# A change to a kernel

A Trainium2 kernel in raw Bass for eight cores. Each change is traced through the code before it is run; then its result is given, and at the end why.

## The inputs

From the reference program:

~~~python
D_MODEL = 1024
BATCH = 32
SEQ = 2048
DEPTH = 1
DEC_BATCH = 32
DEC_SEQ = 32
PAST_LEN = 4096
CHUNK = 64
D_MIX = D_MODEL
D_LRU = D_MIX // 2
D_CONV = D_MIX - D_LRU
LRU_HEADS = 8
LRU_HEAD_DIM = D_LRU // LRU_HEADS
LRU_CONV_W = 4
LRU_C = 8.0
CM_KERNEL = 31
D_FF = ((8 * D_MODEL // 3 + 127) // 128) * 128
N_MOD = 9
EPS = 1e-6
ADA_SCALE = 0.02
kernel_name = "hybrid_rglru_conformer_stream_step"
def setup_inputs(seed: int = 0) -> dict:
    key = jax.random.key(seed)
    ks = jax.random.split(key, 40)
    def nrm(k, shape, scale):
        return jax.random.normal(k, shape, jnp.float32) * scale
    def gain(k, shape):
        return 1.0 + 0.1 * jax.random.normal(k, shape, jnp.float32)
    u = jax.random.uniform(ks[21], (DEPTH, D_LRU), jnp.float32, minval=0.9, maxval=0.999)
    a_base = u ** (1.0 / LRU_C)
    lru_lambda = jnp.log(a_base) - jnp.log1p(-a_base)
    return {
        "x_prompt": nrm(ks[0], (BATCH, SEQ, D_MODEL), 1.0),
        "x_sample": nrm(ks[1], (DEC_BATCH, DEC_SEQ, D_MODEL), 1.0),
        "state_lru_h": nrm(ks[2], (DEPTH, DEC_BATCH, D_LRU), 0.5),
        "state_lru_conv": nrm(ks[3], (DEPTH, DEC_BATCH, LRU_CONV_W - 1, D_LRU), 1.0),
        "state_cm_conv": nrm(ks[4], (DEPTH, DEC_BATCH, CM_KERNEL - 1, D_CONV), 1.0),
        "c_prompt": nrm(ks[5], (BATCH, D_MODEL), 1.0),
        "c_sample": nrm(ks[6], (DEC_BATCH, D_MODEL), 1.0),
        "w_ada": nrm(ks[7], (DEPTH, D_MODEL, N_MOD * D_MODEL), ADA_SCALE),
        "b_ada": nrm(ks[8], (DEPTH, N_MOD * D_MODEL), 0.01),
        "ffn1_g": gain(ks[9], (DEPTH, D_MODEL)),
        "ffn1_wg": nrm(ks[10], (DEPTH, D_MODEL, D_FF), D_MODEL ** -0.5),
        "ffn1_wu": nrm(ks[11], (DEPTH, D_MODEL, D_FF), D_MODEL ** -0.5),
        "ffn1_wd": nrm(ks[12], (DEPTH, D_FF, D_MODEL), D_FF ** -0.5),
        "mix_g": gain(ks[13], (DEPTH, D_MODEL)),
        "w_in": nrm(ks[14], (DEPTH, D_MODEL, 2 * D_LRU + 2 * D_CONV), D_MODEL ** -0.5),
        "lru_conv_w": nrm(ks[15], (DEPTH, LRU_CONV_W, D_LRU), LRU_CONV_W ** -0.5),
        "lru_conv_b": nrm(ks[16], (DEPTH, D_LRU), 0.01),
        "lru_wa": nrm(ks[17], (DEPTH, LRU_HEADS, LRU_HEAD_DIM, LRU_HEAD_DIM), LRU_HEAD_DIM ** -0.5),
        "lru_ba": nrm(ks[18], (DEPTH, D_LRU), 0.01),
        "lru_wx": nrm(ks[19], (DEPTH, LRU_HEADS, LRU_HEAD_DIM, LRU_HEAD_DIM), LRU_HEAD_DIM ** -0.5),
        "lru_bx": nrm(ks[20], (DEPTH, D_LRU), 0.01),
        "lru_lambda": lru_lambda,
        "cm_dw_w": nrm(ks[22], (DEPTH, CM_KERNEL, D_CONV), CM_KERNEL ** -0.5),
        "cm_dw_b": nrm(ks[23], (DEPTH, D_CONV), 0.01),
        "cm_ln_g": gain(ks[24], (DEPTH, D_CONV)),
        "cm_ln_b": nrm(ks[25], (DEPTH, D_CONV), 0.01),
        "out_g_lru": gain(ks[26], (DEPTH, D_LRU)),
        "out_g_conv": gain(ks[27], (DEPTH, D_CONV)),
        "w_out": nrm(ks[28], (DEPTH, D_MIX, D_MODEL), D_MIX ** -0.5),
        "ffn2_g": gain(ks[29], (DEPTH, D_MODEL)),
        "ffn2_wg": nrm(ks[30], (DEPTH, D_MODEL, D_FF), D_MODEL ** -0.5),
        "ffn2_wu": nrm(ks[31], (DEPTH, D_MODEL, D_FF), D_MODEL ** -0.5),
        "ffn2_wd": nrm(ks[32], (DEPTH, D_FF, D_MODEL), D_FF ** -0.5),
        "final_g": gain(ks[33], (D_MODEL,)),
    }
~~~

## The kernel

This version passes the check below. Parts that the changes do not touch are left out, as marked.

~~~python
import contextlib
import numpy as np
import concourse.bass as bass
import concourse.mybir as mybir
from concourse.bass_utils import run_bass_kernel_spmd
F32 = mybir.dt.float32
BF16 = mybir.dt.bfloat16
AF = mybir.ActivationFunctionType
ALU = mybir.AluOpType
NCORES = 8
D = 1024
DFF = 2816
NJ = DFF // 128
DL = 512
SEQ = 2048
DSEQ = 32
NPT = 4 * SEQ
NST = 4 * DSEQ
NTOK = NPT + NST
NSEQ = 8
EPS = 1e-6
NT = 512
COLS = ([(0, 0, SEQ)] + [(4 + q, SEQ + DSEQ * q, SEQ + DSEQ * (q + 1)) for q in range(4)]
        + [(i, NST + SEQ * i, NST + SEQ * (i + 1)) for i in range(1, 4)])
SMALL = 4480
def _tiles(p):
    r = []
    c = 0
    for n in [(512, 256, 256, 384, 384, 384), (256, 512, 512, 512, 384)][p] + (512,) * 12:
        r.append((c, n))
        c += n
    return r
class Heap:
    @staticmethod
    def push(h, x):
        h.append(x)
        i = len(h) - 1
        while i and h[i] < h[(i - 1) >> 1]:
            p = (i - 1) >> 1
            h[i], h[p] = h[p], h[i]
            i = p
    @staticmethod
    def pop(h):
        last = h.pop()
        if not h:
            return last
        top = h[0]
        i, n = 0, len(h)
        while True:
            c = 2 * i + 1
            if c >= n:
                break
            if c + 1 < n and h[c + 1] < h[c]:
                c += 1
            if not h[c] < last:
                break
            h[i] = h[c]
            i = c
        h[i] = last
        return top
class _FakeIns:
    def then_inc(self, *a, **k):
        return self
class _FakeEng:
    def __init__(self):
        self.rec = []
    def __getattr__(self, name):
        def f(*a, **kw):
            self.rec.append((name, a, kw))
            return _FakeIns()
        return f
def _esz(ap):
    return 2 if ap.dtype == BF16 else 4
def _free(ap):
    n = 1
    for d in ap.shape[1:]:
        n *= int(d)
    return n
# ... lines 79 to 81 left out
    def __init__(self, pool):
        self.pool = pool
        self.b = None
        self.uses = 0
    def __getitem__(self, ix):
        if Bank.probe is not None:
            Bank.probe.add(self)
            return Bank.tensors[3][ix]
        return Bank.tensors[self.b][ix]
class Prog:
    ENGS = ('pe', 'act', 'dve', 'pool', 'sp')
    TBL = {AF.Sqrt: ('sqrt_and_others',), AF.Silu: ('silu_and_others',),
# ... lines 94 to 96 left out
    WINDOW = 900
    NSEM = {'sp': 64, 'pool': 24}
    def __init__(self, nc):
        self.nc = nc
        self.ops = []
        self.track = {}
        self.base = nc.sbuf_base + 31 & ~31
        self.banks = {}
        self.untracked = set()
        self.coll = None
        self.free = {'m': [3, 4, 5], 's': [6]}
    def sb(self, name, shape, dt, off):
        return self.nc.alloc_sbuf_tensor_at(name, list(shape), dt, offset=self.base + off)
    def bytes_of(self, ap):
# ... lines 111 to 144 left out
    def tokens(self, aps):
        d = {}
        for ap in aps:
            if ap.tensor.name not in self.untracked:
                toks, m = self.bytes_of(ap)
                for t in toks:
                    d[t] = d.get(t, 0) | m
        return d.items()
    @staticmethod
    def quad(p0, n):
        m = 0
        for q in range(p0 // 32, (p0 + n - 1) // 32 + 1):
            m |= 1 << q
        return m
    def add(self, eng, fn, grp=None, cost=None, lat=None, bat=None, dly=0.0, rd=(), wr=(), aft=()):
        if self.coll is not None:
            Bank.probe = set()
# ... lines 162 to 219 left out
        ops.append(dict(eng=eng, fn=fn, deps=deps, dma=dma, grp=grp, cost=cost or c, lat=lat or l, tbl=tbl, bat=bat, dly=dly))
        return idx
    def fits_banks(self, entry):
        need = [b.pool for b in entry[3] if b.b is None]
        return all(need.count(x) <= len(self.free[x]) for x in need)
    def put(self, entry):
        eng, fn, kw, bs = entry
        for b in bs:
            if b.b is None:
                b.b = self.free[b.pool].pop(0)
        self.add(eng, fn, **kw)
        for b in bs:
            b.uses -= 1
            if not b.uses:
                self.free[b.pool].append(b.b)
# ... lines 235 to 298 left out
        def ready(i):
            Heap.push(later[ops[i]['eng']], (rt[i], i))
# ... lines 301 to 303 left out
        left = n
# ... lines 305 to 377 left out
    def fits(o, tbl):
        return o['tbl'] is None or tbl in o['tbl']
    def emit(self, stack):
# ... lines 381 to 383 left out
        E = self.ENGS
# ... lines 385 to 451 left out
        esem = {e: stack.enter_context(nc.semaphore("s_" + e)) for e in E}
        dsem = {s: stack.enter_context(nc.semaphore("d_%s%d" % s)) for s in sorted(dcnt)}
# ... lines 454 to 474 left out
        def _(e):
            run('pe', e)
        @block.scalar
        def _(e):
            run('act', e)
        @block.vector
        def _(e):
            run('dve', e)
        @block.gpsimd
        def _(e):
            run('pool', e)
        @block.sync
        def _(e):
            run('sp', e)
def build_program():
    nc = bass.Bass("TRN2", target_bir_lowering=False)
    S = Prog(nc)
    es = contextlib.ExitStack()
    def din(name, shape):
        a = nc.dram_tensor(name, list(shape), F32, kind="ExternalInput").ap()
        S.untracked.add(a.tensor.name)
        return a
    def dout(name, shape):
        a = nc.dram_tensor(name, list(shape), F32, kind="ExternalOutput").ap()
        S.untracked.add(a.tensor.name)
        return a
    def dint(name, shape, dt=F32):
        return nc.dram_tensor(name, list(shape), dt, kind="Internal").ap()
# ... lines 503 to 519 left out
    o_cm = dout("o_cm", [128, 4 * NSEQ * 30])
    def segs_of(c0, n):
        r = []
        c = c0
        while c < c0 + n:
            s, lo, hi = next(x for x in COLS if x[1] <= c < x[2])
            e = min(hi, c0 + n)
            r.append((s, c - c0, e - c, c - lo))
            c = e
        return r
    FA, FB = _tiles(0), _tiles(1)
    NF = len(FB)
    NA = len(FA)
    MIX = []
    home = []
    for t, (c0, n) in enumerate(FB):
        for i in range(0, n, 256):
            MIX.append((c0 + i, min(256, n - i)))
            home.append((t, i))
    x1d = dint("x1", [128, 8 * NTOK]).rearrange("p (k n) -> p k n", k=8)
    hmd = dint("hm", [128, 8 * NTOK], BF16).rearrange("p (k n) -> p k n", k=8)
    S.untracked |= {x1d.tensor.name, hmd.tensor.name}
    xdk = xd.rearrange("p (k n) -> p k n", k=8)
    ydk = yd.rearrange("p (k n) -> p k n", k=8)
    def blocks(name, c0, n):
        return [(name, b) for b in range(c0 // 128, (c0 + n) // 128)]
    wguB = dint("wguB", [NJ, 128, 2 * 8 * 128], BF16)
    wddB = dint("wddB", [8, 128, NJ * 128], BF16)
    winB = dint("winB", [16, 128, 8 * 128], BF16)
    woutB = dint("woutB", [128, 8 * D], BF16)
    cud = [dint("cu_%d" % s, [128, 4, 31 + (SEQ if s < 4 else DSEQ)], BF16) for s in range(NSEQ)]
    PS = [es.enter_context(nc.psum_tensor("ps%d" % i, [128, 512], F32)) for i in range(8)]
    for i in range(8):
        S.banks[PS[i].name] = i
    so = [0]
    def small(name, shape, dt):
        n = int(np.prod(shape[1:])) * (2 if dt == BF16 else 4)
        o = so[0]
        so[0] += (n + 31) & ~31
        assert so[0] <= SMALL, so[0]
        return S.sb(name, shape, dt, o)
    AB_A = small("AB_A", [128, 3, 8, NSEQ], F32)
    AB_B = small("AB_B", [128, 3, 8, NSEQ], F32)
    AB_G = small("AB_G", [128, 3, 8, NSEQ], F32)
# ... lines 564 to 573 left out
    LCH = small("LCH", [128, 4, 16], F32)
# ... lines 575 to 581 left out
    class Lay:
        def __init__(self, off):
            self.off = off
        def __call__(self, name, shape, dt):
            n = int(np.prod(shape[1:])) * (2 if dt == BF16 else 4)
            o = self.off
            self.off += (n + 63) & ~63
            assert S.base + W0 + self.off <= nc.sbuf_usable_end, (name, self.off)
            return S.sb(name, shape, dt, W0 + o)
    def kn(ap, n):
        return ap.rearrange("p (k n) -> p k n", n=n)
    def mod_kind(kk, slab, bank, aft=()):
        k3, role = kk // 3, kk % 3
        W, K = (512, 8) if kk < 3 else (128, 4)
# ... lines 596 to 602 left out
                def mm(e, g=g, sl=sl, k0=k0):
                    for c in range(W // 128):
                        ch = g * (W // 128) + c
                        for k in range(K):
                            r = e.matmul(PS[bank][:, ch * 8:ch * 8 + 8], lhsT=sl[:, k, c * 128:(c + 1) * 128],
                                         rhs=cT[:, k0 + k, :], start=(k0 + k == 0), stop=(k0 + k == 7))
                    return r
                S.add('pe', mm)
        src = PS[bank][:, 0:64].rearrange("p (k s) -> p k s", s=8)
        bias = badT[:, kk * 8:kk * 8 + 8].unsqueeze(2).to_broadcast([128, 8, 8])
# ... lines 613 to 620 left out
    def rstd(out, ps, n):
        bid[0] += 1
        b = bid[0]
        S.add('act', lambda e: e.activation(out=out, in_=ps() if callable(ps) else ps, func=AF.Ln, scale=1.0 / n, bias=epsc[:, 0:1]), bat=b)
        S.add('act', lambda e: e.activation(out=out, in_=out, func=AF.Exp, scale=-0.5), bat=b)
    def hprime(out, x, rs, k3, k, segs):
        for (s, o, n, _) in segs:
            S.add('dve', lambda e, s=s, o=o, n=n: e.scalar_tensor_tensor(
                out=out[:, o:o + n], in0=x[:, o:o + n], scalar=AB_A[:, k3, k, s:s + 1], in1=rs[:, o:o + n],
                op0=ALU.mult, op1=ALU.mult))
        for (s, o, n, _) in segs:
            S.add('dve', lambda e, s=s, o=o, n=n: e.tensor_scalar(
                out=out[:, o:o + n], in0=out[:, o:o + n], scalar1=AB_B[:, k3, k, s:s + 1], scalar2=None, op0=ALU.add))
    def resid(x, ps, k3, k, segs):
        for (s, o, n, _) in segs:
            S.add('dve', lambda e, s=s, o=o, n=n: e.scalar_tensor_tensor(
                out=x[:, o:o + n], in0=(ps() if callable(ps) else ps)[:, o:o + n], scalar=AB_G[:, k3, k, s:s + 1], in1=x[:, o:o + n],
                op0=ALU.mult, op1=ALU.add))
    def mmg(out, pairs, start=True, stop=True):
        def f(e):
            o = out() if callable(out) else out
            for i, (l, r) in enumerate(pairs):
                x = e.matmul(o, lhsT=l, rhs=r, start=start and i == 0, stop=stop and i == len(pairs) - 1)
            return x
        S.add('pe', f)
    LA = Lay(0)
# ... lines 647 to 651 left out
    XO = LA.off
    XA = [LA("XA%d" % i, [128, 8, NT], F32) for i in range(2)]
# ... lines 654 to 657 left out
    SQ = W0 + LA.off - 2048 - 3072
# ... lines 659 to 661 left out
    XU = W0 + XO + 16384 + 8192
    XB = S.sb("XB", [128, 8, 256], F32, XU - 8192)
    XC = S.sb("XC", [128, 8, 256], F32, XU)
# ... lines 665 to 671 left out
    CMH = S.sb("CMH", [128, 4, 120], F32, stg)
    CMB = S.sb("CMB", [128, 4, 4, 31], BF16, stg + 1920)
    CMZ = S.sb("CMZ", [128, 4, 31], BF16, stg + 1920 + 1024)
    def xbuf(t):
        return (XA[0], XB, XC)[t] if t < 3 else XA[(t + 1) % 2]
    def hbuf(t):
        return (hT1, hTs, hTr)[t] if t < 3 else hT1
    def rsof(t):
        return rsB if t == 2 else rs1
    def loadx(t):
        c0, n = FA[t]
        for q in range(4):
            S.add('sp', lambda e, q=q: e.dma_start(out=xbuf(t)[:, 2 * q:2 * q + 2, 0:n], in_=xdk[:, 2 * q:2 * q + 2, c0:c0 + n]))
    def sumsq(x, k, n, bank, acc, tmp, hi, lo):
        q = tmp[k % len(tmp)] if k else acc
        S.add('act', lambda e: e.activation(out=q[:, 0:n], in_=x, func=AF.Square))
        if k:
            S.add('dve', lambda e: e.tensor_tensor(out=acc[:, 0:n], in0=acc[:, 0:n], in1=q[:, 0:n], op=ALU.add))
        if k == 7:
            twosum(acc[:, 0:n], hi[:, 0:n], lo[:, 0:n], lambda: bank[:, 0:n])
    def twosum(acc, hi, lo, out):
        S.add('dve', lambda e: e.tensor_copy(out=hi, in_=acc))
        S.add('dve', lambda e: e.tensor_tensor(out=lo, in0=acc, in1=hi, op=ALU.subtract))
        mmg(out, [(ones[:], hi), (ones[:], lo)])
    def stats1(t):
        n = FA[t][1]
        for k in range(8):
            if t == 2:
                sumsq(XC[:, k, :], k, n, PS[6], rsB, [tqB], hiB, loB)
            else:
                sumsq(xbuf(t)[:, k, 0:n], k, n, PS[6], rs1, tq0 if t == 0 else tq1, sq1[2], sq1[1])
        rstd(rsof(t)[:, 0:n], PS[6][:, 0:n], D)
    def hp1(t):
        h = hbuf(t)
        for k in range(8):
            hprime(h[:, k], xbuf(t)[:, k], rsof(t), 0, k, segs_of(*FA[t]))
    def hm1(t):
        c0, n = FA[t]
        rstd(rs1[:, 0:n], PS[7][:, 0:n], D)
        for k in range(8):
            st = sq1[k % 3]
            hprime(st, xbuf(t)[:, k], rs1, 1, k, segs_of(c0, n))
            S.add('sp', lambda e, k=k, st=st: e.dma_start(out=hmd[:, k, c0:c0 + n], in_=st[:, 0:n]),
                  wr=blocks('hm', c0, n), grp=('hm', t))
    nb = [0]
    def bank1():
        nb[0] += 1
        return PS[nb[0] % 5]
    def gu1(t, j, h, a):
        nt = FA[t][1]
        pg, pu = bank1(), bank1()
        if t == 0 and j < 2:
            return [(pg, pu)]
        mmg(pg[:, 0:nt], [(Wgu[:, j, 0, k, :], h[:, k, 0:nt]) for k in range(8)])
        mmg(pu[:, 0:nt], [(Wgu[:, j, 1, k, :], h[:, k, 0:nt]) for k in range(8)])
        glu1(t, j, pg, pu, a)
    def glu1(t, j, pg, pu, a):
        nt = FA[t][1]
        sj = sg1[j % 2]
        S.add('act', lambda e: e.activation(out=sj[:, 0:nt], in_=pg[:, 0:nt], func=AF.Silu))
        S.add('dve', lambda e: e.tensor_tensor(out=a, in0=pu[:, 0:nt], in1=sj[:, 0:nt], op=ALU.mult))
    def down1(t, m, a, p=None):
        c0, nt = FA[t]
        X = xbuf(t)
        p = p or bank1()
        mmg(p[:, 0:nt], [(Wd[:, m, j, :], a(j)) for j in range(11)], True, False)
        mmg(p[:, 0:nt], [(Wd[:, m, j, :], a(j)) for j in range(11, NJ)], False, True)
        resid(X[:, m], p, 0, m, segs_of(c0, nt))
        sumsq(X[:, m, 0:nt], m, nt, PS[7], rs1, tq1, sq1[2], sq1[1])
        if m % 4 == 3:
            S.add('sp', lambda e: e.dma_start(out=x1d[:, m - 3:m + 1, c0:c0 + nt], in_=X[:, m - 3:m + 1, 0:nt]),
                  wr=blocks('x1', c0, nt), grp=('x1', t))
    def aT(t):
        nt = FA[t][1]
        return lambda j: aT1[:, j, 0:nt]
    def wguload(g):
        S.add('pool', lambda e: e.dma_start(out=Wgu[:, 2 * g:2 * g + 2],
                                            in_=wgu[0][g].rearrange("p (j u k n) -> p j u k n", j=2, u=2, k=8)))
# ... lines 750 to 799 left out
    for t in range(2, NA):
        c0, nt = FA[t]
        for kk in kinds.get(t, ()):
            mod_kind(kk, slab1, 5)
        if t == 4:
            S.add('sp', lambda e: e.dma_start(out=V5T[:], in_=v5d.rearrange("p (c v) -> p c v", c=4)))
            S.add('sp', lambda e: e.dma_start(out=LCH[:], in_=lchd.rearrange("p (c v) -> p c v", c=4)))
            for a in range(2):
                S.add('dve', lambda e, a=a: e.tensor_scalar(out=der[:, :, a], in0=V5T[:, :, 5 + a], scalar1=0.5, scalar2=None, op0=ALU.mult))
            S.add('act', lambda e: e.activation(out=der[:, :, 2], in_=V5T[:, :, 7], func=AF.Exp, scale=-1.0), bat='d')
            S.add('act', lambda e: e.activation(out=der[:, :, 2], in_=der[:, :, 2], func=AF.Ln, bias=epsc[:, 1:2]), bat='d')
            S.add('dve', lambda e: e.tensor_scalar(out=der[:, :, 3], in0=der[:, :, 2], scalar1=-4.0, scalar2=None, op0=ALU.mult))
            S.add('dve', lambda e: e.tensor_scalar(out=der[:, :, 2], in0=der[:, :, 2], scalar1=-8.0, scalar2=None, op0=ALU.mult))
        if t == NA - 1:
            S.add('sp', lambda e: e.dma_start(out=CMH[:], in_=cmhd.rearrange("p (c v) -> p c v", c=4)))
            S.add('pool', lambda e: e.memset(CMZ[:], 0.0))
            S.add('pool', lambda e: e.memset(CMB[:], 0.0))
            S.add('pool', lambda e: e.tensor_scalar(
                out=CMB[:, :, :, 1:31], in0=CMH[:].rearrange("p c (q v) -> p c q v", q=4), scalar1=2.0, scalar2=0.0,
                op0=ALU.mult, op1=ALU.add))
            for s in range(4):
                S.add('sp', lambda e, s=s: e.dma_start(out=cud[s][:, :, 0:31], in_=CMZ[:]))
                S.add('sp', lambda e, s=s: e.dma_start(out=cud[4 + s][:, :, 0:31], in_=CMB[:, :, s, :]))
        for j in range(NJ):
            if j == 2:
                hm1(t - 1 if t > 2 else 0)
            if j == 3 and t + 1 < NA:
                loadx(t + 1)
            if j == 12 and t + 1 < NA:
                stats1(t + 1)
            gu1(t, j, hbuf(t), aT1[:, j, 0:nt])
            if j % 6 == 5 and casts:
                o, i = casts.pop()
                S.add('pool', lambda e, o=o, i=i: e.dma_start(out=o, in_=i), aft=(len(S.ops) - 1,))
        if t + 1 < NA:
# ... lines 835 to 840 left out
    S.coll = None
    assert not casts, len(casts)
    LB = Lay(0)
# ... lines 844 to 846 left out
    MN = 256
    hTm = [LB("hTm%d" % i, [128, 8, MN], BF16) for i in range(2)]
    lx = LB("LX", [128, 4, 272], F32)
    BA = LB("BA", [128, 4, MN], F32)
    YL = LB("YL", [128, 4, MN], BF16)
    TR = LB("TR", [128, 4, MN], F32)
    TI = LB("TI", [128, 4, MN], F32)
    GL = LB("GL", [128, 4, MN], F32)
    U = LB("U", [128, 4, MN], BF16)
    tC = LB("tC", [128, 2, MN], F32)
    fb = LB("fb", [128, 2, MN], F32)
    stk = [LB("stk%d" % i, [128, 4, MN + 28], BF16) for i in range(2)]
    V = LB("V", [128, 4, MN], F32)
    assert LB.off <= 90112, LB.off
    fa = LB("fa", [128, 2, MN], F32)
    RS = [LB("RS%d" % i, [128, MN], F32) for i in range(3)]
    MT = LB("MT", [128, 8, MN], BF16)
    hb = [MT[:, 4 + i] for i in range(2)]
    CMO = [LB("CMO%d" % i, [128, 4, 30], F32) for i in range(2)]
    LHO = LB("LHO", [128, 4, 8], F32)
    Wout = LB("Wout", [128, 8, D], BF16)
    NGU, NDN = 6, 3
# ... lines 869 to 872 left out
    X2 = [LB("X2_%d" % i, [128, 8, NT], F32) for i in range(2)]
# ... lines 874 to 883 left out
    S.coll = tail
    for h in range(2):
        S.add('sp', lambda e, h=h: e.dma_start(out=Wout[:, 4 * h:4 * h + 4, :], in_=kn(woutB[:, h * 4096:(h + 1) * 4096], D)))
    S.coll = None
    def vs(c, i):
        return V5T[:, c, i:i + 1]
    nf = [0]
    kc = [0]
    Bank.tensors = PS
    def bankm():
        return Bank('m')
    def bankf():
        nf[0] += 1
        return PS[(0, 1, 2, 7)[nf[0] % 4]]
    def pair(p, nt):
        return p[:].rearrange("p (c n) -> p c n", c=2)[:, :, 0:nt]
    def mixer(i):
        c0, nt = MIX[i]
        t, off = home[i]
        segs = segs_of(c0, nt)
        hm = hTm[i % 2]
        lo = []
        w = 0
        for (s, o, n, b) in segs:
            lo.append(w)
            w += 3 + n
        pl = MIX[i - 1][1] if i else 0
        A = S.coll = []
        S.add('sp', lambda e: e.dma_start(out=hm[:, :, 0:nt], in_=hmd[:, :, c0:c0 + nt]), rd=blocks('hm', c0, nt))
        def ends(s, o, n, b):
            return s >= 4 or b + n == SEQ
        def zmm(p, m, col):
            mmg(lambda: p[:, col:col + nt], [(Win[:, m, k, :], hm[:, k, 0:nt]) for k in range(8)])
        def fold(q, out):
            S.add('dve', lambda e: e.tensor_tensor(out=fb[:, :, 0:nt], in0=q[:, 0:2, 0:nt], in1=q[:, 2:4, 0:nt], op=ALU.add))
            S.add('dve', lambda e: e.tensor_tensor(out=out[:, 0:nt], in0=fb[:, 0, 0:nt], in1=fb[:, 1, 0:nt], op=ALU.add))
        def foldsq(V, out):
            for z, T in ((0, fa), (2, fb)):
                S.add('act', lambda e, z=z, T=T: e.activation(out=T[:, :, 0:nt], in_=V[:, z:z + 2, 0:nt], func=AF.Square))
            S.add('dve', lambda e: e.tensor_tensor(out=fa[:, :, 0:nt], in0=fa[:, :, 0:nt], in1=fb[:, :, 0:nt], op=ALU.add))
            S.add('dve', lambda e: e.tensor_tensor(out=out[:, 0:nt], in0=fa[:, 0, 0:nt], in1=fa[:, 1, 0:nt], op=ALU.add))
        La = S.coll = []
        for (s, o, n, b), w in zip(segs, lo):
            if s >= 4:
                S.add('pool', lambda e, w=w, q=s - 4: e.tensor_copy(out=lx[:, :, w:w + 3], in_=LCH[:, :, 3 * q:3 * q + 3]))
            elif b == 0:
                S.add('pool', lambda e, w=w: e.memset(lx[:, :, w:w + 3], 0.0))
            else:
                S.add('pool', lambda e, w=w: e.tensor_copy(out=lx[:, :, w:w + 3], in_=lx[:, :, pl:pl + 3]))
        for h in range(2):
            p = bankm()
            for c in (2 * h, 2 * h + 1):
                zmm(p, c, 256 * (c % 2))
            for (s, o, n, b), w in zip(segs, lo):
                S.add('act', lambda e, p=p, h=h, o=o, n=n, w=w: e.activation(
                    out=lx[:, 2 * h:2 * h + 2, w + 3:w + 3 + n], in_=pair(p, nt)[:, :, o:o + n], func=AF.Copy))
            for c in (2 * h, 2 * h + 1):
                runs = [(BA[:, c, o:o + n], [lx[:, c, w + k:w + k + n] for k in range(4)]) for (s, o, n, b), w in zip(segs[:1], lo)]
                if len(segs) > 1:
                    o, w = segs[1][1], lo[1]
                    runs.append((BA[:, c, o:o + NST].rearrange("p (q n) -> p q n", q=4),
                                 [lx[:, c, w:w + 4 * 35].rearrange("p (q n) -> p q n", q=4)[:, :, k:k + DSEQ] for k in range(4)]))
                for y, xk in runs:
                    S.add('dve', lambda e, c=c, y=y, xk=xk: e.tensor_scalar(
                        out=y, in0=xk[0], scalar1=vs(c, 0), scalar2=vs(c, 4), op0=ALU.mult, op1=ALU.add))
                    for k in range(1, 4):
                        S.add('dve', lambda e, c=c, y=y, xk=xk, k=k: e.scalar_tensor_tensor(
                            out=y, in0=xk[k], scalar=vs(c, k), in1=y, op0=ALU.mult, op1=ALU.add))
            S.add('act', lambda e, h=h: e.activation(out=YL[:, 2 * h:2 * h + 2, 0:nt], in_=BA[:, 2 * h:2 * h + 2, 0:nt], func=AF.Copy))
            for a, T in ((0, TR), (1, TI)):
                p = bankm()
                for c in (2 * h, 2 * h + 1):
                    mmg(lambda p=p, c=c: p[:, 256 * (c % 2):256 * (c % 2) + nt], [(Wab[:, a, c, :], YL[:, c, 0:nt])])
                for c in (2 * h, 2 * h + 1):
                    S.add('act', lambda e, p=p, a=a, c=c, T=T: e.activation(
                        out=T[:, c, 0:nt], in_=p[:, 256 * (c % 2):256 * (c % 2) + nt], func=AF.Tanh, scale=0.5, bias=der[:, c, a:a + 1]))
            S.add('dve', lambda e, h=h: e.scalar_tensor_tensor(
# ... lines 961 to 966 left out
        Lb = S.coll = []
# ... lines 968 to 1003 left out
        for c in range(4):
            S.add('dve', lambda e, c=c: e.scalar_tensor_tensor(
                out=MT[:, c, 0:nt], in0=GL[:, c, 0:nt], scalar=vs(c, 42), in1=RS[0][:, 0:nt], op0=ALU.mult, op1=ALU.mult))
        S.coll = A
        for h in range(2):
            pa, pv = bankm(), bankm()
            for c in (2 * h, 2 * h + 1):
                zmm(pa, 12 + c, 256 * (c % 2))
            for c in (2 * h, 2 * h + 1):
                zmm(pv, 8 + c, 256 * (c % 2))
            S.add('act', lambda e, pa=pa: e.activation(out=tC[:, :, 0:nt], in_=pair(pa, nt), func=AF.Tanh, scale=0.5))
            S.add('dve', lambda e, h=h, pv=pv: e.scalar_tensor_tensor(
                out=U[:, 2 * h:2 * h + 2, 0:nt], in0=tC[:, :, 0:nt], scalar=1.0, in1=pair(pv, nt), op0=ALU.add, op1=ALU.mult))
            for (s, o, n, b) in segs:
                S.add('sp', lambda e, h=h, s=s, o=o, n=n, b=b: e.dma_start(
                    out=cud[s][:, 2 * h:2 * h + 2, 31 + b:31 + b + n], in_=U[:, 2 * h:2 * h + 2, o:o + n]))
                if ends(s, o, n, b):
                    S.add('dve', lambda e, h=h, pv=pv, s=s, o=o, n=n: e.scalar_tensor_tensor(
                        out=CMO[s % 2][:, 2 * h:2 * h + 2, :], in0=tC[:, :, o + n - 30:o + n], scalar=1.0,
                        in1=pair(pv, nt)[:, :, o + n - 30:o + n], op0=ALU.add, op1=ALU.mult))
                    S.add('dve', lambda e, h=h, s=s: e.tensor_scalar(
                        out=CMO[s % 2][:, 2 * h:2 * h + 2, :], in0=CMO[s % 2][:, 2 * h:2 * h + 2, :], scalar1=0.5, scalar2=None, op0=ALU.mult))
                    S.add('sp', lambda e, h=h, s=s: e.dma_start(
                        out=o_cm.rearrange("p (c v) -> p c v", c=4)[:, 2 * h:2 * h + 2, 30 * s:30 * s + 30],
                        in_=CMO[s % 2][:, 2 * h:2 * h + 2, :]))
        Cb = S.coll = []
        for c in range(4):
            if len(segs) > 1 or c % 2 == 0:
                p = bankm()
            for gi, (sg, col) in enumerate([(segs, 256 * (c % 2))] if len(segs) == 1 else [(segs[:1], 0), (segs[1:], 256)]):
                sk = stk[kc[0] % 2]
                kc[0] += 1
                cw = [o - sg[0][1] + 28 * j for j, (s, o, n, b) in enumerate(sg)]
                tot = cw[-1] + sg[-1][2]
                for r in range(4):
                    for (s, o, n, b), w in zip(sg, cw):
                        S.add('sp', lambda e, c=c, r=r, s=s, n=n, b=b, w=w, sk=sk: e.dma_start(
                            out=sk[32 * r:32 * r + 32, :, w:w + n + 28],
                            in_=cud[s].rearrange("(q h) c l -> h q c l", q=4)[:, :, c, b + r:b + r + n + 28]), grp=('k', i, c, gi))
                def conv(e, c=c, p=p, col=col, sk=sk, tot=tot):
                    for m in range(8):
                        for q in range(4):
                            x = e.matmul(p[32 * q:32 * q + 32, col:col + tot], lhsT=Dst[:, 4 * c + q, m, :],
                                         rhs=sk[:, q, 4 * m:4 * m + tot], start=(m == 0), stop=(m == 7))
                    return x
                S.add('pe', conv)
                for (s, o, n, b), w in zip(sg, cw):
                    S.add('act', lambda e, c=c, p=p, col=col, o=o, n=n, w=w: e.activation(
                        out=V[:, c, o:o + n], in_=p[:, col + w:col + w + n], func=AF.Identity, scale=0.5, bias=vs(c, 39)))
        z2 = Bank('s')
        fold(V, hb[0])
        foldsq(V, hb[1])
        mmg(lambda: z2[:, 0:nt], [(ones[:], hb[0][:, 0:nt])])
        mmg(lambda: z2[:, 256:256 + nt], [(ones[:], hb[1][:, 0:nt])])
        S.add('act', lambda e: e.activation(out=RS[1][:, 0:nt], in_=z2[:, 0:nt], func=AF.Copy, scale=1.0 / DL))
        S.add('dve', lambda e: e.tensor_tensor(out=RS[2][:, 0:nt], in0=RS[1][:, 0:nt], in1=RS[1][:, 0:nt], op=ALU.mult))
        S.add('dve', lambda e: e.scalar_tensor_tensor(out=RS[2][:, 0:nt], in0=z2[:, 256:256 + nt], scalar=1.0 / DL,
                                                      in1=RS[2][:, 0:nt], op0=ALU.mult, op1=ALU.subtract))
        rstd(RS[2][:, 0:nt], RS[2][:, 0:nt], 1)
        def bc(x):
            return x[:, 0:nt].unsqueeze(1).to_broadcast([128, 4, nt])
        S.add('pool', lambda e: e.tensor_tensor(out=V[:, :, 0:nt], in0=V[:, :, 0:nt], in1=bc(RS[1]), op=ALU.subtract))
        S.add('dve', lambda e: e.tensor_tensor(out=V[:, :, 0:nt], in0=V[:, :, 0:nt], in1=bc(RS[2]), op=ALU.mult))
        for c in range(4):
            S.add('act', lambda e, c=c: e.activation(out=V[:, c, 0:nt], in_=V[:, c, 0:nt], func=AF.Silu, scale=vs(c, 40), bias=vs(c, 41)))
        z3 = Bank('s')
        foldsq(V, hb[0])
        mmg(lambda: z3[:, 0:nt], [(ones[:], hb[0][:, 0:nt])])
        rstd(RS[1][:, 0:nt], lambda: z3[:, 0:nt], DL)
        for c in range(4):
            S.add('dve', lambda e, c=c: e.scalar_tensor_tensor(
                out=MT[:, 4 + c, 0:nt], in0=V[:, c, 0:nt], scalar=vs(c, 43), in1=RS[1][:, 0:nt], op0=ALU.mult, op1=ALU.mult))
        E = S.coll = []
        S.add('sp', lambda e: e.dma_start(out=X2[t % 2][:, :, off:off + nt], in_=x1d[:, :, c0:c0 + nt]), rd=blocks('x1', c0, nt))
        X = X2[t % 2]
        z4 = Bank('s')
        for h in range(4):
            p = bankm()
            for m in (2 * h, 2 * h + 1):
                mmg(lambda p=p, m=m: p[:, 256 * (m % 2):256 * (m % 2) + nt],
                    [(Wout[:, k, m * 128:(m + 1) * 128], MT[:, k, 0:nt]) for k in range(8)])
            for m in (2 * h, 2 * h + 1):
                resid(X[:, m, off:off + nt], lambda p=p, m=m: p[:, 256 * (m % 2):256 * (m % 2) + nt], 1, m, segs)
            q = fb if h else fa
            S.add('act', lambda e, h=h, q=q: e.activation(out=q[:, :, 0:nt], in_=X[:, 2 * h:2 * h + 2, off:off + nt], func=AF.Square))
            if h:
                S.add('dve', lambda e: e.tensor_tensor(out=fa[:, :, 0:nt], in0=fa[:, :, 0:nt], in1=fb[:, :, 0:nt], op=ALU.add))
        S.add('dve', lambda e: e.tensor_tensor(out=rsX[:, off:off + nt], in0=fa[:, 0, 0:nt], in1=fa[:, 1, 0:nt], op=ALU.add))
        twosum(rsX[:, off:off + nt], hb[0][:, 0:nt], hb[1][:, 0:nt], lambda: z4[:, 0:nt])
        rstd(rsX[:, off:off + nt], lambda: z4[:, 0:nt], D)
        S.coll = None
        return A, La, Lb, Cb, E
    fdone = [0]
    class Step:
        def __init__(self, lists):
            self.lists = [x for x in lists if x]
            self.at = [0] * len(self.lists)
            self.n = sum(map(len, self.lists))
        def step(self):
            c = [(self.at[k] / len(x), k) for k, x in enumerate(self.lists)
                 if self.at[k] < len(x) and S.fits_banks(x[self.at[k]])]
            if not c:
                return False
            k = min(c)[1]
            S.put(self.lists[k][self.at[k]])
            self.at[k] += 1
            return True
        def left(self):
            return self.n - sum(self.at)
    def hp2(t, off, n):
        S.coll = r = []
        for k in range(8):
            hprime(hT2[:, k, off:off + n], X2[t % 2][:, k, off:off + n], rsX[:, off:off + n], 2, k, segs_of(FB[t][0] + off, n))
        S.coll = None
        return r
    ng = [0]
    nd = [0]
    def ffn2(t):
        c0, nt = FB[t]
        segs = segs_of(c0, nt)
        X = X2[t % 2]
        S.coll = r = []
        for j in range(NJ):
            pp = []
            for u in range(2):
                w = rgu[ng[0] % NGU]
                ng[0] += 1
                S.add('sp', lambda e, j=j, u=u, w=w: e.dma_start(out=w[:], in_=kn(wguB[j][:, u * 1024:(u + 1) * 1024], 128)))
                p = bankf()
                pp.append(p)
                mmg(p[:, 0:nt], [(w[:, k, :], hT2[:, k, 0:nt]) for k in range(8)])
            sj = sg2[j % 2]
            S.add('act', lambda e, p=pp[0], sj=sj: e.activation(out=sj[:, 0:nt], in_=p[:, 0:nt], func=AF.Silu))
            S.add('dve', lambda e, j=j, p=pp[1], sj=sj: e.tensor_tensor(
                out=aT2[:, j, 0:nt], in0=p[:, 0:nt], in1=sj[:, 0:nt], op=ALU.mult))
        S.coll = r2 = []
        zz = Bank('s')
        for m in range(8):
            p = bankf()
            for h in range(2):
                w = rdn[nd[0] % NDN]
                nd[0] += 1
                S.add('sp', lambda e, m=m, h=h, w=w: e.dma_start(out=w[:], in_=kn(wddB[m][:, h * 1408:(h + 1) * 1408], 128)))
                mmg(p[:, 0:nt], [(w[:, j, :], aT2[:, 11 * h + j, 0:nt]) for j in range(11)], h == 0, h == 1)
            resid(X[:, m], p, 2, m, segs)
            sumsq(X[:, m, 0:nt], m, nt, zz, rsY, tq2, sq2[0], sq2[1])
        rstd(rsY[:, 0:nt], lambda: zz[:, 0:nt], D)
        for m in range(8):
            S.add('dve', lambda e, m=m: e.scalar_tensor_tensor(
                out=X[:, m, 0:nt], in0=X[:, m, 0:nt], scalar=fgT[:, m:m + 1], in1=rsY[:, 0:nt], op0=ALU.mult, op1=ALU.mult))
            if m % 4 == 3:
                S.add('sp', lambda e, m=m: e.dma_start(out=ydk[:, m - 3:m + 1, c0:c0 + nt],
                                                       in_=X[:, m - 3:m + 1, 0:nt]))
        S.coll = None
        return r, r2
    mixes = [[i for i in range(len(MIX)) if home[i][0] == t] for t in range(NF)]
    mp = [mixer(i) for i in range(len(MIX))] + [((), (), (), (), ())]
    mx = []
    for i in range(len(MIX)):
        A1, La1 = mp[i + 1][0], mp[i + 1][1]
        Lb, Cb, E = mp[i][2:]
        mx.append(([Step([Lb, Cb, A1]), Step([E, La1])], home[i][0], home[i][1], MIX[i][1]))
    front = [Step([mp[0][0], mp[0][1]])]
    mdone = [0]
    pend = []
    def mstep():
        g = mx[mdone[0]]
        q = front[0] if front else g[0][0] if g[0][0].left() else g[0][1]
        if q is g[0][1] and fdone[0] < g[1] - 1:
            return False
        if not q.step():
            return False
        if front and not front[0].left():
            front.pop()
        if not g[0][1].left():
            mdone[0] += 1
            pend.append(hp2(*g[1:]))
        return True
    def mpos():
        if mdone[0] == len(mx):
            return mdone[0]
        a, b = mx[mdone[0]][0]
        return mdone[0] + 1 - (a.left() + b.left()) / (a.n + b.n)
    KNOT = 0.15
    X0 = [FB[t][1] for t in range(NF)]
# ... lines 1189 to 1195 left out
    def target(x):
        for (xa, ma), (xb, mb) in zip(knots, knots[1:]):
            if x <= xb:
                return ma + (mb - ma) * (x - xa) / (xb - xa)
        return len(mx)
    def follow(ops, xa, xb):
        for i, o in enumerate(ops):
            x = xa + (xb - xa) * i / len(ops)
            while mdone[0] < len(mx) and mpos() < target(x):
                if not mstep():
                    break
            while not S.fits_banks(o):
                assert mstep()
            S.put(o)
    n0 = sum(q.n for g in mx[:len(mixes[0])] for q in g[0]) + front[0].n
    it = 0
    k = 0
    while mdone[0] < len(mixes[0]):
        assert mstep()
        k += 1
        while it < len(tail) and it * n0 < 3 * k * len(tail) and S.fits_banks(tail[it]):
            S.put(tail[it])
            it += 1
    for o in tail[it:]:
        S.put(o)
    for t in range(NF):
        r, r2 = ffn2(t)
        for h in pend:
            for o in h:
                S.put(o)
        pend.clear()
        xa = sum(X0[:t])
        xb = xa + X0[t]
# ... lines 1229 to 1236 left out
        fdone[0] = t + 1
# ... lines 1238 to 1243 left out
    def gu(g, u):
        a = np.stack([f(g)[0].reshape(8, 128, NJ, 128), f(u)[0].reshape(8, 128, NJ, 128)])
        return np.ascontiguousarray(
            a.reshape(2, 8, 128, NJ // 2, 2, 128).transpose(3, 2, 4, 0, 1, 5)).reshape(NJ // 2, 128, 4096)
    def down(w):
        return np.ascontiguousarray(f(w)[0].reshape(NJ, 128, 4, 2, 128).transpose(2, 1, 3, 0, 4)).reshape(4, 128, 2 * NJ * 128)
    def chan(a):
        r = a.shape[0]
        return np.ascontiguousarray(a.reshape(r, 4, 128).transpose(2, 1, 0)).reshape(128, 4 * r)
# ... lines 1253 to 1301 left out
def kernel(**inputs):
# ... lines 1303 to 1305 left out
    R = res.results
    def back(r, name, n):
        return r[name].reshape(128, 4, NSEQ, n).transpose(2, 3, 1, 0).reshape(NSEQ, n, DL)
# ... lines 1309 to 1321 left out
~~~

## The check

Each version is built for the chip and then run in the instruction-level simulator with its race detector on. The run must end, and the outputs must be finite and agree with the reference within bounds. A version can fail by a data race, a semaphore race, a deadlock, NaN or inf, wrong values, a read of memory that it has not written, or a refusal by the build. The simulator fills memory that was never written with NaN and refuses most reads of bytes that still belong to an earlier tile.

## Change 1, to the kernel above

~~~diff
--- before.py
+++ after.py
@@ -547,7 +547,8 @@
     wddB = dint("wddB", [8, 128, NJ * 128], BF16)
     winB = dint("winB", [16, 128, 8 * 128], BF16)
     woutB = dint("woutB", [128, 8 * D], BF16)
-    cud = [dint("cu_%d" % s, [128, 4, 31 + (SEQ if s < 4 else DSEQ)], BF16) for s in range(NSEQ)]
+    cud = [dint("cu_%d" % s, [128, 4, 31 + SEQ], BF16) for s in range(4)]
+    cus = dint("cu_s", [128, 4, 4 * 63], BF16)
     PS = [es.enter_context(nc.psum_tensor("ps%d" % i, [128, 512], F32)) for i in range(8)]
     for i in range(8):
         S.banks[PS[i].name] = i
@@ -819,7 +820,7 @@
                 op0=ALU.mult, op1=ALU.add))
             for s in range(4):
                 S.add('sp', lambda e, s=s: e.dma_start(out=cud[s][:, :, 0:31], in_=CMZ[:]))
-                S.add('sp', lambda e, s=s: e.dma_start(out=cud[4 + s][:, :, 0:31], in_=CMB[:, :, s, :]))
+                S.add('sp', lambda e, s=s: e.dma_start(out=cus[:, s].rearrange("p (q l) -> p q l", q=4)[:, :, 0:31], in_=CMB[:, s]))
         for j in range(NJ):
             if j == 2:
                 hm1(t - 1 if t > 2 else 0)
@@ -902,6 +903,8 @@
         t, off = home[i]
         segs = segs_of(c0, nt)
         hm = hTm[i % 2]
+        sample = segs[0][0] >= 4
+        assert sample or len(segs) == 1
         lo = []
         w = 0
         for (s, o, n, b) in segs:
@@ -938,11 +941,10 @@
                 S.add('act', lambda e, p=p, h=h, o=o, n=n, w=w: e.activation(
                     out=lx[:, 2 * h:2 * h + 2, w + 3:w + 3 + n], in_=pair(p, nt)[:, :, o:o + n], func=AF.Copy))
             for c in (2 * h, 2 * h + 1):
-                runs = [(BA[:, c, o:o + n], [lx[:, c, w + k:w + k + n] for k in range(4)]) for (s, o, n, b), w in zip(segs[:1], lo)]
-                if len(segs) > 1:
-                    o, w = segs[1][1], lo[1]
-                    runs.append((BA[:, c, o:o + NST].rearrange("p (q n) -> p q n", q=4),
-                                 [lx[:, c, w:w + 4 * 35].rearrange("p (q n) -> p q n", q=4)[:, :, k:k + DSEQ] for k in range(4)]))
+                runs = [(BA[:, c, 0:nt], [lx[:, c, k:k + nt] for k in range(4)])]
+                if sample:
+                    runs = [(BA[:, c, 0:nt].rearrange("p (q n) -> p q n", q=4),
+                             [lx[:, c, 0:4 * 35].rearrange("p (q n) -> p q n", q=4)[:, :, k:k + DSEQ] for k in range(4)])]
                 for y, xk in runs:
                     S.add('dve', lambda e, c=c, y=y, xk=xk: e.tensor_scalar(
                         out=y, in0=xk[0], scalar1=vs(c, 0), scalar2=vs(c, 4), op0=ALU.mult, op1=ALU.add))
@@ -1014,28 +1016,48 @@
             S.add('act', lambda e, pa=pa: e.activation(out=tC[:, :, 0:nt], in_=pair(pa, nt), func=AF.Tanh, scale=0.5))
             S.add('dve', lambda e, h=h, pv=pv: e.scalar_tensor_tensor(
                 out=U[:, 2 * h:2 * h + 2, 0:nt], in0=tC[:, :, 0:nt], scalar=1.0, in1=pair(pv, nt), op0=ALU.add, op1=ALU.mult))
-            for (s, o, n, b) in segs:
-                S.add('sp', lambda e, h=h, s=s, o=o, n=n, b=b: e.dma_start(
-                    out=cud[s][:, 2 * h:2 * h + 2, 31 + b:31 + b + n], in_=U[:, 2 * h:2 * h + 2, o:o + n]))
-                if ends(s, o, n, b):
-                    S.add('dve', lambda e, h=h, pv=pv, s=s, o=o, n=n: e.scalar_tensor_tensor(
-                        out=CMO[s % 2][:, 2 * h:2 * h + 2, :], in0=tC[:, :, o + n - 30:o + n], scalar=1.0,
-                        in1=pair(pv, nt)[:, :, o + n - 30:o + n], op0=ALU.add, op1=ALU.mult))
-                    S.add('dve', lambda e, h=h, s=s: e.tensor_scalar(
-                        out=CMO[s % 2][:, 2 * h:2 * h + 2, :], in0=CMO[s % 2][:, 2 * h:2 * h + 2, :], scalar1=0.5, scalar2=None, op0=ALU.mult))
-                    S.add('sp', lambda e, h=h, s=s: e.dma_start(
-                        out=o_cm.rearrange("p (c v) -> p c v", c=4)[:, 2 * h:2 * h + 2, 30 * s:30 * s + 30],
-                        in_=CMO[s % 2][:, 2 * h:2 * h + 2, :]))
+            if sample:
+                def q4(x, lo, hi):
+                    return x.rearrange("p (q n) -> p q n", q=4)[:, :, lo:hi]
+                for c in (2 * h, 2 * h + 1):
+                    S.add('sp', lambda e, c=c: e.dma_start(out=cus[:, c].rearrange("p (q l) -> p q l", q=4)[:, :, 31:63],
+                                                           in_=U[:, c, 0:nt].rearrange("p (q n) -> p q n", q=4)), grp=('cus', i))
+                for c in range(2):
+                    S.add('dve', lambda e, c=c, pv=pv: e.scalar_tensor_tensor(
+                        out=q4(tC[:, c, 128:248], 0, 30), in0=q4(tC[:, c, 0:nt], 2, 32), scalar=1.0,
+                        in1=q4(pv[:, 256 * c:256 * c + nt], 2, 32), op0=ALU.add, op1=ALU.mult))
+                S.add('dve', lambda e: e.tensor_scalar(out=tC[:, :, 128:248], in0=tC[:, :, 128:248], scalar1=0.5, scalar2=None, op0=ALU.mult))
+                S.add('sp', lambda e, h=h: e.dma_start(
+                    out=o_cm.rearrange("p (c v) -> p c v", c=4)[:, 2 * h:2 * h + 2, 120:240], in_=tC[:, :, 128:248]))
+            else:
+                for (s, o, n, b) in segs:
+                    S.add('sp', lambda e, h=h, s=s, o=o, n=n, b=b: e.dma_start(
+                        out=cud[s][:, 2 * h:2 * h + 2, 31 + b:31 + b + n], in_=U[:, 2 * h:2 * h + 2, o:o + n]))
+                    if ends(s, o, n, b):
+                        S.add('dve', lambda e, h=h, pv=pv, s=s, o=o, n=n: e.scalar_tensor_tensor(
+                            out=CMO[s % 2][:, 2 * h:2 * h + 2, :], in0=tC[:, :, o + n - 30:o + n], scalar=1.0,
+                            in1=pair(pv, nt)[:, :, o + n - 30:o + n], op0=ALU.add, op1=ALU.mult))
+                        S.add('dve', lambda e, h=h, s=s: e.tensor_scalar(
+                            out=CMO[s % 2][:, 2 * h:2 * h + 2, :], in0=CMO[s % 2][:, 2 * h:2 * h + 2, :], scalar1=0.5, scalar2=None, op0=ALU.mult))
+                        S.add('sp', lambda e, h=h, s=s: e.dma_start(
+                            out=o_cm.rearrange("p (c v) -> p c v", c=4)[:, 2 * h:2 * h + 2, 30 * s:30 * s + 30],
+                            in_=CMO[s % 2][:, 2 * h:2 * h + 2, :]))
         Cb = S.coll = []
         for c in range(4):
-            if len(segs) > 1 or c % 2 == 0:
+            if c % 2 == 0:
                 p = bankm()
-            for gi, (sg, col) in enumerate([(segs, 256 * (c % 2))] if len(segs) == 1 else [(segs[:1], 0), (segs[1:], 256)]):
+            for gi, (sg, col) in enumerate([(segs, 256 * (c % 2))]):
                 sk = stk[kc[0] % 2]
                 kc[0] += 1
                 cw = [o - sg[0][1] + 28 * j for j, (s, o, n, b) in enumerate(sg)]
                 tot = cw[-1] + sg[-1][2]
                 for r in range(4):
+                    if sample:
+                        for q in range(4):
+                            S.add('sp', lambda e, c=c, r=r, q=q, sk=sk: e.dma_start(
+                                out=sk[32 * r:32 * r + 32, q, 0:240].rearrange("h (s l) -> h s l", s=4),
+                                in_=cus[32 * q:32 * q + 32, c].rearrange("h (s l) -> h s l", s=4)[:, :, r:r + 60]), grp=('k', i, c, gi))
+                        continue
                     for (s, o, n, b), w in zip(sg, cw):
                         S.add('sp', lambda e, c=c, r=r, s=s, n=n, b=b, w=w, sk=sk: e.dma_start(
                             out=sk[32 * r:32 * r + 32, :, w:w + n + 28],
@@ -1047,6 +1069,11 @@
                                          rhs=sk[:, q, 4 * m:4 * m + tot], start=(m == 0), stop=(m == 7))
                     return x
                 S.add('pe', conv)
+                if sample:
+                    S.add('act', lambda e, c=c, p=p, col=col: e.activation(
+                        out=V[:, c, 0:nt].rearrange("p (q n) -> p q n", q=4),
+                        in_=p[:, col:col + 240].rearrange("p (q n) -> p q n", q=4)[:, :, 0:32], func=AF.Identity, scale=0.5, bias=vs(c, 39)))
+                    continue
                 for (s, o, n, b), w in zip(sg, cw):
                     S.add('act', lambda e, c=c, p=p, col=col, o=o, n=n, w=w: e.activation(
                         out=V[:, c, o:o + n], in_=p[:, col + w:col + w + n], func=AF.Identity, scale=0.5, bias=vs(c, 39)))
@@ -1073,8 +1100,9 @@
         for c in range(4):
             S.add('dve', lambda e, c=c: e.scalar_tensor_tensor(
                 out=MT[:, 4 + c, 0:nt], in0=V[:, c, 0:nt], scalar=vs(c, 43), in1=RS[1][:, 0:nt], op0=ALU.mult, op1=ALU.mult))
+        XL = S.coll = []
+        S.add('sp', lambda e: e.dma_start(out=X2[t % 2][:, :, off:off + nt], in_=x1d[:, :, c0:c0 + nt]), rd=blocks('x1', c0, nt))
         E = S.coll = []
-        S.add('sp', lambda e: e.dma_start(out=X2[t % 2][:, :, off:off + nt], in_=x1d[:, :, c0:c0 + nt]), rd=blocks('x1', c0, nt))
         X = X2[t % 2]
         z4 = Bank('s')
         for h in range(4):
@@ -1092,7 +1120,7 @@
         twosum(rsX[:, off:off + nt], hb[0][:, 0:nt], hb[1][:, 0:nt], lambda: z4[:, 0:nt])
         rstd(rsX[:, off:off + nt], lambda: z4[:, 0:nt], D)
         S.coll = None
-        return A, La, Lb, Cb, E
+        return A, La, Lb, Cb, E, XL
     fdone = [0]
     class Step:
         def __init__(self, lists):
@@ -1157,17 +1185,19 @@
         S.coll = None
         return r, r2
     mixes = [[i for i in range(len(MIX)) if home[i][0] == t] for t in range(NF)]
-    mp = [mixer(i) for i in range(len(MIX))] + [((), (), (), (), ())]
+    mp = [mixer(i) for i in range(len(MIX))] + [((), (), (), (), (), ())]
     mx = []
     for i in range(len(MIX)):
         A1, La1 = mp[i + 1][0], mp[i + 1][1]
-        Lb, Cb, E = mp[i][2:]
-        mx.append(([Step([Lb, Cb, A1]), Step([E, La1])], home[i][0], home[i][1], MIX[i][1]))
+        Lb, Cb, E, XL = mp[i][2:]
+        mx.append(([Step([Lb, Cb, A1]), Step([E, La1])], home[i][0], home[i][1], MIX[i][1], XL))
     front = [Step([mp[0][0], mp[0][1]])]
     mdone = [0]
     pend = []
     def mstep():
         g = mx[mdone[0]]
+        if g[4] and fdone[0] >= g[1] - 1:
+            S.put(g[4].pop())
         q = front[0] if front else g[0][0] if g[0][0].left() else g[0][1]
         if q is g[0][1] and fdone[0] < g[1] - 1:
             return False
@@ -1177,7 +1207,7 @@
             front.pop()
         if not g[0][1].left():
             mdone[0] += 1
-            pend.append(hp2(*g[1:]))
+            pend.append(hp2(*g[1:4]))
         return True
     def mpos():
         if mdone[0] == len(mx):
~~~

### Trace

1. The hunks, in order.
 - `cud` shrinks to four DRAM tensors. `cus` [128, 4, 252] bf16 is new.
 - The history write goes to `cus[:, s]`, columns 0:31 of each 63, from `CMB[:, s]`.
 - `mixer` gains `sample` and an assert.
 - The `runs` over `lx`/`BA` are rewritten.
 - The `U` store gets a sample path to `cus`, and the `o_cm` output one through `tC[:, :, 128:248]`.
 - Cb takes one bank `p` per two chunks, sample loads of `stk` come from `cus`, and one ACT evacuation replaces four.
 - The load of `X2[t % 2]` moves from E to a new list `XL`.
 - `mp` and `mx` carry XL. `mstep` puts XL at its top, and `hp2(*g[1:4])` follows suit.

2. Tile shapes. `_tiles(1)` starts 256, 512, 512, 512, 384, which sums to 2176. MIX 0 is 0:256, MIX 7 is 1792:2048, MIX 8 is 2048:2176 and MIX 9 starts at 2176. COLS puts the samples at 2048:2176, so MIX 8 holds exactly segments 4..7. Every other mix has one segment with s < 4, since 2048 divides by 256. The assert holds, and no `cud[s]` with s ≥ 4 remains in the printed lines.

3. Does `cus` hold what the conv reads? The history write with s = 0..3 now indexes the channel chunk: CMB is [p, c, q, v], so `CMB[:, s]` is [128, 4 sequences, 31]. It fills l = 0..30. The `U` store fills l = 31..62 from [128, 4, 32]. The read `[:, :, r:r + 60]` ends at 63 for r = 3. Every byte has a writer under the name `cus`, which is not put in `untracked`. The dependency code in `add` and `bytes_of` is left out.

4. The conv for MIX 8. `cw` = 0, 60, 120, 180 and `tot` = 212. The four r and four q loads fill `sk[32r.., q, 0:240]`. The last rhs slice at m = 7 is 28:240, inside what was loaded. The outputs are columns 0:212 and 256:468 of one bank. Evacuation reads `[:, :, 0:32]` of four blocks of 60, whose last column is 211. That closes the unwritten-read question.

5. Does the shared bank break accumulation? The Trainium skill's PSUM page says a `start` clears bits over a bank and quadrant, not data. The c-even group has all eight m done inside one `conv` before c-odd starts, and each q writes its own quadrant. The clear therefore meets no open group. ACT reading c-even against PE writing c-odd is the pattern every one-segment mix already produces; the waits come from `add`, whose body is left out.

6. `lx` and `BA`. For samples lo = 0, 35, 70, 105. The view 0:140 in fours of 35, `[:, :, k:k + 32]`, reads at most column 139, and `w + 3 + n` for the last is 140. For one segment w = 0, so `k:k + nt` matches. Numbers agree.

7. The `o_cm` path. `q4(tC[:, c, 128:248], 0, 30)` is 4×30. The inputs are columns 2:32 of each 32, the last 30 tokens. The only PSUM input of the DVE instruction is `pv`, and the output is SBUF fp32. Output columns 120:240 are 30·s for s = 4..7. For h = 1 the tanh rewrites only 0:128 while the h = 0 DMA reads 128:248; the later DVE write to 128:248 is a tracked overlap. Operands are legal and values right.

8. XL against later FFN tiles. `fdone[0] >= g[1] - 1` means ffn2(t-2) has been put, the last user of `X2[t % 2]`. E runs only under the same condition, and the top of the same call puts XL first. So E never precedes its load, and XL has no banks, so `S.put` needs no check.

9. XL for MIX 0 against `tail`. The loop is `assert mstep()`, `k += 1`, then `while ... it * n0 < 3 * k * len(tail)` puts tail entries. `tail` was filled before; its start is in omitted lines 835 to 840, where the last tile's `down1` calls also must lie, and Wout's loads are its end. On the first `mstep`, g = mx[0], g[4] is non-empty and 0 ≥ -1 holds. XL is therefore put at k = 0, before `tail[0]`. Previously this load was in E, after front and all of Step([Lb, Cb, A1]), while tail is paced to be out by about a third of n0. So one load has moved across the whole tail.

10. Does `X2_0` share bytes with what tail reads? Layer B restarts at `Lay(0)`. `assert LB.off <= 90112` after `V` equals Wgu's size: 22·2·8·128·2 = 90112. The front buffers thus sit over Wgu, which `down1` does not use. X2 is not covered by that assert.
 - Summing on from the buffers: V ends at 45824 plus the Win, Wab and Dst set (32768 + 2048 + 8192), about 88832. Then fa 2048, RS 3072, MT 4096, CMO 1024, LHO 128, Wout 16384 give about 115584.
 - Six gate/up slots of 2048 and three down slots of 2816 give 136320. With hT2 (8192) and aT2 (22528) also ahead, X2_0 starts near 167040. Lines 869 to 872 are left out, so this order is inferred.
 - Layer A: Wgu 90112, Wd 45056, aT1 22528, hT1 8192 give XO near 165888, then XA[0] of 16384. NA = 18, and the last tile 17 uses `XA[(17 + 1) % 2]` = XA[0].

11. Could another order avoid it? If X2_0 began lower, near 136320, it would cover aT1; at 115584 it would cover Wd. `down1` reads both. Dead space during tail includes hT1 (8192 bytes) and XA[1], which begins near 182272. X2's two buffers need 32768 bytes, so X2_0 cannot start there within about 208 KiB. With layer A in that order no placement is safe; the exact offsets remain in left-out lines.

12. What the overlap does. XL writes tokens 0..255 of x1, 1024 bytes in each 2048, for eight chunks. Dependency tracking keeps program order, so the DMA waits for earlier users of those bytes and the tail's `resid` waits for the DMA. That is ordered, so no race is reported. `resid(X[:, m], p, 0, m, ...)` then adds the FFN result to x1 of other tokens in XA[0]. The stored x1 and the hm of the last 512 columns come out finite and wrong, and y follows. Had aT1 been hit instead, fp32 halves read as bf16 could make NaN.

13. Weighing. The sample path of steps 3 to 7 closes in every count. The one open fault is the early XL put in front of `tail`: certain on every schedule if the inferred overlap holds. It is ordered but reversed in program order, so wrong values are the likeliest form. NaN is second, and a pass needs a layout or tail content unlike the one the sizes imply.

Verdict before the run: it gives wrong values (chance of passing: 27 in 100).

### Result

The version read memory that it had not written, or went out of bounds.

~~~text
RuntimeError: Attempt to read data for sbuf tensor XA0_58 (id: 21) accessed memory that's potentially conflicting with
  - X2_0_152 (line 109, 
~~~

## Trying a fix

Steps 9 and 10 found it. In the message, `X2_0_152` is the buffer that the early `XL` load writes, and `XA0_58` is XA[0], still read by `tail` afterwards; the rest is cut. The load of MIX 0 has to wait until `tail` is out.

~~~diff
--- before.py
+++ after.py
@@ -1197,5 +1197,5 @@
     def mstep():
         g = mx[mdone[0]]
-        if g[4] and fdone[0] >= g[1] - 1:
+        if g[4] and fdone[0] >= g[1] - 1 and (it == len(tail) or not g[0][0].left()):
             S.put(g[4].pop())
         q = front[0] if front else g[0][0] if g[0][0].left() else g[0][1]
~~~

The load of MIX 0 now follows the last `tail` entry, or at the latest stands just before E, where the passing kernel had it. E still never precedes its load, because E starts only once `g[0][0]` is empty. The `XL` loads of later mixes come after the rest of `tail` is put. The remaining risk is the sample path, which the simulator had likely not reached, with its `cus` transfers and their tracking in left-out lines. Chance of passing: 84 in 100.

The patched version passed the check.

The run confirms that mix 0's `XL` load must follow the `tail` reads, and the sample path agreed with the reference; no chip run was made. The patch cures the order, giving up the load's place at the first `mstep`. Its second arm does not check `tail`. If entries were left for `for o in tail[it:]:`, `it` would stay short and later loads would fall back to E's place; that loop could advance `it`.

## Why change 1 failed

The rule is the page's check: the simulator refuses most reads of bytes that still belong to an earlier tile. It applies to buffers laid over one another by offset, whatever waits order the accesses. The exact reading instruction is likely `resid`, `sumsq` or the x1 store of the last tile; the lines that put those calls are left out.

Before the change, the load stood in E, after front and mix 0's first Step, while `it * n0 < 3 * k * len(tail)` paced the tail out early, banks permitting.

A chip would be harmed too (not run): the load overwrites live residual values before the tail uses them.

The trace in hindsight. Steps 9 and 10 reached the cause, and their sums recount: 115584, 136320 and 167040 for layer B, 165888 for `XA[0]`, so with the inferred order the two buffers overlap. The forecast failed in steps 12 and 13. Step 12 expects stored values that are "finite and wrong"; step 13 makes wrong values the likeliest form. Both assumed that an ordered read through the old name would be executed. The check's text says that the simulator "refuses most reads of bytes that still belong to an earlier tile". `XA0` and `X2_0` are separate tensors over the same bytes, and the refusal came before any output was compared. The form of the failure could be read from the check beforehand. Step 12 also counts too many columns with "the last 512 columns": by its own 1024 bytes in each 2048, the load touches 256 of them.

Step 11's claim that "no placement is safe" rested on an inferred order of layer A, and the forecast did not need it. It also counts both `X2` buffers, though only `X2_0` is loaded early; alone at 182272 it would end at 198656, so a layout that sets it apart is not ruled out. The patched version passed without touching the sample path, so the check found no second fault behind the first.

To carry over. When a load is moved earlier into a buffer laid over an older one, list every operation still waiting to be put that reads, under the older name, bytes that the load writes. If one remains and nothing writes those bytes again under the older name before it, expect this checker to refuse that read before any output is compared, even where dependencies order the accesses.
